# A change to a kernel

A Trainium2 kernel in raw Bass. Each change is traced through the code before it is run; then its result is given, and at the end why.

## The inputs

From the reference program:

~~~python
D_MODEL = 1024
BATCH = 1
SEQ = 1024
DEPTH = 1
DEC_BATCH = 8
DEC_SEQ = 16
PAST_LEN = 512
CHUNK = 64
N_MEM = 256
FOX_HEAD_DIM = 64
FOX_HEADS = D_MODEL // 128
FOX_WIDTH = FOX_HEADS * FOX_HEAD_DIM
POOL_WINDOWS = (2, 4, 8, 16)
POOL_GROUPS = 4
POOL_WIDTH = D_MODEL // 2
POOL_GROUP_DIM = POOL_WIDTH // POOL_GROUPS
POOL_HIST = 15
MEM_HEADS = 4
MEM_WIDTH = D_MODEL // 2
MEM_HEAD_DIM = MEM_WIDTH // MEM_HEADS
N_BRANCH = 3
D_FF = 4 * D_MODEL
Q_BLOCK = 128
EPS = 1e-6
FORGET_BIAS = 2.0
SPLIT_SIZES = (FOX_WIDTH, FOX_WIDTH, FOX_WIDTH, FOX_HEADS, POOL_WIDTH, MEM_WIDTH, N_BRANCH * D_MODEL)
IN_DIM = 3 * FOX_WIDTH + FOX_HEADS + POOL_WIDTH + MEM_WIDTH + N_BRANCH * D_MODEL
kernel_name = 'fox_pool_memory_hybrid_stream_step'
_drawn_inputs = setup_inputs
def setup_inputs(seed: int = 0) -> dict:
    key = jax.random.key(seed)
    ks = jax.random.split(key, 24)
    def nrm(k, shape, scale=1.0):
        return scale * jax.random.normal(k, shape, jnp.float32)
    D = D_MODEL
    return {
        'x_prompt': nrm(ks[0], (BATCH, SEQ, D)),
        'x_sample': nrm(ks[1], (DEC_BATCH, DEC_SEQ, D)),
        'mem_prompt': nrm(ks[2], (BATCH, N_MEM, D)),
        'cache_fox_k': nrm(ks[3], (DEPTH, DEC_BATCH, PAST_LEN, FOX_HEADS, FOX_HEAD_DIM)),
        'cache_fox_v': nrm(ks[4], (DEPTH, DEC_BATCH, PAST_LEN, FOX_HEADS, FOX_HEAD_DIM)),
        'cache_fox_logf': jax.nn.log_sigmoid(FORGET_BIAS + nrm(ks[5], (DEPTH, DEC_BATCH, PAST_LEN, FOX_HEADS), 0.5)),
        'cache_pool': nrm(ks[6], (DEPTH, DEC_BATCH, POOL_HIST, POOL_WIDTH)),
        'cache_mem_k': nrm(ks[7], (DEPTH, DEC_BATCH, N_MEM, MEM_HEADS, MEM_HEAD_DIM)),
        'cache_mem_v': nrm(ks[8], (DEPTH, DEC_BATCH, N_MEM, MEM_HEADS, MEM_HEAD_DIM)),
        'g_attn': 1.0 + nrm(ks[9], (DEPTH, D), 0.1),
        'w_in': nrm(ks[10], (DEPTH, D, IN_DIM), D ** -0.5),
        'b_f': FORGET_BIAS + nrm(ks[11], (DEPTH, FOX_HEADS), 0.1),
        'w_pool': nrm(ks[12], (DEPTH, POOL_GROUPS, POOL_GROUP_DIM, POOL_GROUP_DIM), POOL_GROUP_DIM ** -0.5),
        's_pool': 1.0 + nrm(ks[13], (DEPTH, POOL_WIDTH), 0.1),
        'g_mem': 1.0 + nrm(ks[14], (DEPTH, D), 0.1),
        'w_mkv': nrm(ks[15], (DEPTH, D, 2 * MEM_WIDTH), D ** -0.5),
        'w_br_fox': nrm(ks[16], (DEPTH, FOX_WIDTH, D), FOX_WIDTH ** -0.5),
        'w_br_pool': nrm(ks[17], (DEPTH, POOL_WIDTH, D), POOL_WIDTH ** -0.5),
        'w_br_mem': nrm(ks[18], (DEPTH, MEM_WIDTH, D), MEM_WIDTH ** -0.5),
        'w_out': nrm(ks[19], (DEPTH, D, D), D ** -0.5),
        'g_mlp': 1.0 + nrm(ks[20], (DEPTH, D), 0.1),
        'w_up': nrm(ks[21], (DEPTH, D, D_FF), D ** -0.5),
        'w_down': nrm(ks[22], (DEPTH, D_FF, D), D_FF ** -0.5),
        'g_final': 1.0 + nrm(ks[23], (D,), 0.1),
    }
def setup_inputs(seed=0):
    import zlib
    import numpy as np
    out = dict(_drawn_inputs(seed))
    spreads = {}
    factors = {}
    for name, (base, spread) in spreads.items():
        noise = np.random.default_rng([zlib.crc32(name.encode()), seed]).standard_normal(out[name].shape)
        drawn = base * np.exp(spread * noise) if base else spread * noise
        out[name] = __import__('jax').numpy.asarray(drawn.astype(out[name].dtype))
    for name, factor in factors.items():
        out[name] = (out[name] * factor).astype(out[name].dtype)
    return out
~~~

## The kernel

This version passes the check below. Parts that the changes do not touch are left out, as marked.

~~~python
from contextlib import ExitStack
from dataclasses import dataclass
import concourse.bass as bass
from concourse import mybir
ALU = mybir.AluOpType
ACT = mybir.ActivationFunctionType
F32 = mybir.dt.float32
F32R = mybir.dt.float32r
AX_X = mybir.AxisListType.X
P = 128
BIG = 2.0 ** 127
EPS = 1e-6
COMBOS = ((0, 0), (0, 1), (1, 0))
# ... lines 14 to 23 left out
def encoder_program(nc, x_prompt, x_sample, mem_prompt, cache_fox_k, cache_fox_v, cache_fox_logf, cache_pool,
# ... lines 25 to 29 left out
    SEQ = x_prompt.shape[1]
    NB, NQ = x_sample.shape[0], x_sample.shape[1]
    PAST = cache_fox_k.shape[2]
    FH, FD = cache_fox_k.shape[3], cache_fox_k.shape[4]
    MH, MD = cache_mem_k.shape[3], cache_mem_k.shape[4]
    NMEM = mem_prompt.shape[1]
# ... lines 36 to 39 left out
    KT = D // P
    BT = FW // P
    QT = SEQ // P
    NT = QT + 1
    T = NT * P
    TB = T // 3
    MT = NMEM // P
    ST = PAST // P
# ... lines 48 to 50 left out
    assert NB * NQ == P and FH * NQ == P and FW == PW == MH * MD == 512 and T == 3 * TB and SEQ == 1024
    C_F = 3 * FW
    C_U = C_F + FH
    C_QM = C_U + PW
# ... lines 55 to 60 stand in the diff
    wbr = [rows(w_br_fox), rows(w_br_pool), rows(w_br_mem)]
    xp_rows = x_prompt.rearrange("a (t p) d -> p (a t) d", p=P)
    xs_rows = x_sample.rearrange("b q d -> (b q) d")
# ... lines 64 to 67 left out
    vs_out = new_fox_v_s.rearrange("l b q h d -> (l b q) (h d)")
    mk_out = new_mem_k_p.rearrange("l a (t p) h d -> p (l a t) (h d)", p=P)
    mv_out = new_mem_v_p.rearrange("l a (t p) h d -> p (l a t) (h d)", p=P)
    negc_p = nc.dram_tensor("negc_prompt", (FH // 2, 2 * SEQ), F32, kind="Internal").ap()
# ... lines 72 to 80 left out
    def add(kind, i, j=0, src=None, kt=KT, blocks=3, halves=None, hi=0, c=-1):
        last = plan[-1] if plan else None
# ... lines 83 to 126 left out
    for it in range(NCH + 1):
# ... lines 128 to 137 left out
    at = {(s.kind, s.i, s.j): s for s in plan}
# ... lines 139 to 178 left out
    with ExitStack() as ctx:
        def sem(name):
            return ctx.enter_context(nc.semaphore(name))
        ps = ctx.enter_context(nc.psum_tensor("ps", [P, 8, 512], F32))
# ... lines 183 to 185 left out
        def tensor(name, shape, at, dt=F32):
            size = 4
            for n in shape[1:]:
                size *= n
            assert at % 32 == 0 and at + size <= SIZE, (name, at, size)
            return nc.alloc_sbuf_tensor_at(name, shape, dt, offset=BASE + at)
        def parts(name, shape, at):
            size = 4
            for n in shape[1:]:
                size *= n
            return [tensor(f"{name}_hi", shape, at, F32R), tensor(f"{name}_lo", shape, at + size, F32R)]
        A_AT, X_AT, W_AT = 0, 8 * KT * T, 8 * KT * T + 8 * BT * T
        C_AT = W_AT + 6 * 4 * KT * P
        A = parts("act", [P, KT, T], A_AT)
        X = parts("branch", [P, BT, T], X_AT)
        x_raw = tensor("branch_raw", [P, BT, T], X_AT + 4 * BT * T)
        w_raw = [tensor(f"w_raw{k}", [P, KT, P], W_AT + 4096 * k) for k in range(2)]
        W = [parts(f"w{k}", [P, KT, P], W_AT + 8192 + 8192 * k) for k in range(2)]
        ident = tensor("ident", [P, P], C_AT)
        kept = [tensor(f"negc_kept{k}", [P, P], C_AT + 512 + 512 * k) for k in range(2)]
        mask_new = tensor("mask_new", [P, NQ], C_AT + 1600)
        eps_t = tensor("eps_t", [P, 1], C_AT + 1664)
        s_col = tensor("s_col", [P, BT], C_AT + 1696)
        g_col = tensor("g_col", [P, KT], C_AT + 1728)
        cnt_col = tensor("cnt_col", [P, 16], C_AT + 1760)
# ... lines 211 to 216 stand in the diff
        x_in = [tensor(f"x_in{k}", [P, D], R_AT + 4096 * k) for k in range(4)]
        xs = [tensor(f"xs{k}", [P, D], R_AT + 16384 + 4096 * k) for k in range(3)]
        x_sq = tensor("x_sq", [P, D], R_AT + 28672)
        g_x = tensor("g_x", [P, D], R_AT + 32768)
        g_m = tensor("g_m", [P, D], R_AT + 36864)
        ME = [tensor(f"memn_{x}", [P, KT, NMEM], X_AT + 4 * T * (2 + BT * n), F32R) for n, x in enumerate(("hi", "lo"))]
        f_x, f_e, f_nl = [tensor(f"f_{n}", [FH, T], R2_AT + 4608 * k) for k, n in enumerate(("x", "e", "nl"))]
        f_zero = tensor("f_zero", [NB * FH, SEQ], R2_AT + 13824)
        f_c = tensor("f_c", [FH, SEQ], R2_AT + 17920)
# ... lines 226 to 247 left out
        fk = tensor("fox_k", [P, 2, SEQ], R2_AT + 16384, F32R)
# ... lines 249 to 254 left out
        kst = [tensor(f"kst{k}", [P, NMEM], R2_AT + 32768 + 1024 * k) for k in range(2)]
        QS = parts("qs", [P, BT, P], R3_AT + 5120)
        KS = parts("ks", [P, BT, P], R3_AT + 9216)
# ... lines 258 to 267 stand in the diff
        mv = parts("mem_v", [P, MT, 512], R_AT + 16384)
        mq_raw = [tensor(f"mem_q_raw{k}", [P, SEQ], R_AT + 24576 + 4096 * k) for k in range(2)]
        mq = [parts(f"mem_q{k}", [P, SEQ], R_AT + 32768 + 8192 * k) for k in range(2)]
        mp = [tensor(f"mem_p{k}", [P, NMEM], R_AT + (49152 + 1024 * k if k < 2 else 71680)) for k in range(3)]
        mpt = parts("mem_pt", [P, MT, 2 * P], R_AT + 51200)
        mo = [tensor(f"mem_o{k}", [P, SEQ], R_AT + 55296 + 4096 * k) for k in range(2)]
        mqs_raw = tensor("mqs_raw", [P, BT, P], R_AT + 63488)
# ... lines 275 to 281 stand in the diff
        gate1 = tensor("gate1", [P, T], R3_AT + 1536)
        gate2 = tensor("gate2", [P, T], R_AT + 4 * 7 * T)
        prod1 = [tensor(f"prod1{k}", [P, TB], R3_AT + 6144 + 1536 * k) for k in range(2)]
        prev = [tensor(f"prev{k}", [P, TB], R3_AT + 9216 + 1536 * k) for k in range(3)]
        M = parts("merge", [P, KT, T], R_AT)
        H = tensor("h", [P, KT, T], X_AT)
        E_AT = R_AT + 8 * KT * T
# ... lines 289 to 291 left out
        ones = tensor("ones", [P, P], E_AT + 16896)
# ... lines 293 to 314 left out
        fs = group("forget", "log", "turned", "tok", "cache_in", "new_in",
                   "cache_turned", "ext", "c", "cs", "c_stored", "stored", "b_in", "made")
        po = group("pool", "hist_in", "w_in", "w_hi", "w_lo", "hist_t", "clear", "u", "tail_t", "tail", "step",
                   "pooled", "d_hi", "d_lo", "stored", "mix", "mix_hi", "mix_lo")
        LOG = {n: i + 1 for i, n in enumerate(("sum", "neg", "exp", "plus", "ln", "logf", "neg_logf"))}
        tok_full = sem("tok_full")
        tok_stored = [sem(f"tok_stored{k}") for k in range(NTOK)]
        kst_stored = sem("kst_stored")
        at_s = group("at", "s_over", "s_read", "negmax", "exp", "recip", "p_ready", "t_over", "pt_hi", "pt_lo",
# ... lines 324 to 330 stand in the diff
        me = group("mem", "in", "hi", "lo", "q_in0", "q_in1", "q_hi", "q_lo")
        xr = group("refill", "in", "hi", "lo")
        ou = group("out", "xtok_in0", "xtok_in1", "turned", "x", "hg_hi", "hg_lo", "sq", "acc", "summed",
                   "rooted", "rstd")
        ff = group("ffn", "a", "hi", "lo")
        fin = group("fin", "turned", "h", "sq", "part", "root", "recip", "y")
        y_stored = [sem(f"y_stored{k}") for k in range(3)]
        lw = group("w_last", "in", "hi", "lo")
# ... lines 339 to 373 left out
        def split_hi(act, c):
# ... lines 375 to 380 left out
            nc.scalar.activation(W[c % 2][0][:, 0:kt, :], w_raw[c % 2][:, 0:kt, :], ACT.Copy).then_inc(w_hi, 1)
        def forget_hi(act):
            act.wait_ge(raw_full[0], 16)
            act.wait_ge(consts_made, 2)
            nc.scalar.activation(W[0][0][:, :, 0:FH], w_raw[0][:, :, 0:FH], ACT.Copy).then_inc(w_hi, 1)
        def forget_lo(dve):
            dve.wait_ge(w_hi, 1)
            nc.vector.tensor_tensor(W[0][0][:, :, F_LO:F_LO + FH], w_raw[0][:, :, 0:FH],
                                    W[0][0][:, :, 0:FH].bitcast(F32), ALU.subtract).then_inc(w_lo, 1)
        def split_lo(dve, c):
# ... lines 391 to 394 left out
            nc.vector.tensor_tensor(W[c % 2][1][:, 0:kt, :], w_raw[c % 2][:, 0:kt, :],
                                    W[c % 2][0][:, 0:kt, :].bitcast(F32), ALU.subtract).then_inc(w_lo, 1)
# ... lines 397 to 405 left out
        def place(u):
            c = query_tile(u) % 2 if u < UNITS else u % 2
            return slice(c * P, (c + 1) * P)
        def col(group_of, u):
            return group_of[u % 4]
        def turned_rows():
# ... lines 412 to 418 stand in the diff
            return u[:, 16 + SEQ:UW].rearrange("p (b t) -> p b t", b=NB)
        def mix_bank(n):
            return ps[:, (0, 1, 4)[n % 3], 0:TB]
        def norm_tile(t):
            if t < NT:
                return A, slice(t * P, (t + 1) * P), g_x, (xp_rows[:, t, :] if t < QT else xs_rows)
            return ME, slice((t - NT) * P, (t - NT + 1) * P), g_m, mem_rows[:, t - NT, :]
# ... lines 426 to 452 left out
        def _(sp):
# ... lines 454 to 479 left out
            sp.wait_ge(xn["turned"], NT + MT)
            sp.dma_start(p_hist[:], cache_pool.rearrange("l b j c -> (l b j) c")).then_inc(po["hist_in"], 16)
            sp.dma_start(wp_raw[:], w_pool.rearrange("l g c d -> c (l g) d")).then_inc(po["w_in"], 16)
            def forget(what):
                if what == "scan":
                    sp.wait_ge(fs["log"], LOG["neg_logf"])
                    for i in range(NB):
                        sp.dma_start(f_ext[i * FH:(i + 1) * FH, PAST:PAST + NQ],
                                     f_nl[:, SEQ + i * NQ:SEQ + (i + 1) * NQ]).then_inc(fs["new_in"], 16)
# ... lines 489 to 496 left out
                if what == "cs":
                    sp.wait_ge(fs["cs"], 1)
                    sp.dma_start(negc_s.rearrange("(r q) c -> r q c", q=NQ),
                                 f_cs[:].unsqueeze(1).broadcast_to([NB * FH, NQ, PAST + NQ])).then_inc(fs["c_stored"], 16)
            def load_negc(p):
# ... lines 502 to 506 left out
                for h in range(2):
                    sp.dma_start(negc[:, h, :], negc_p[p, h * SEQ:(h + 1) * SEQ].partition_broadcast(P)
# ... lines 509 to 513 left out
            def load_values(a, i):
                if a.base + i:
                    sp.wait_ge(sa["v_lo"], a.base + i)
# ... lines 517 to 524 stand in the diff
                sp.dma_start(sf["bias"][:], negc_s[i * FH * NQ:(i + 1) * FH * NQ, :]).then_inc(sa["bias_in"], 16)
            def fox(p, s):
                if s == 17 and p == BT - 1:
                    sp.wait_ge(at_s["t_over"], UNITS)
                    load_keys(samples[0], 0)
                if s == 18:
                    sp.wait_ge(at_s["o_done"], 8 * (p + 1))
                    sp.dma_start(o_fox[:, p, :], fo[:]).then_inc(at_s["o_stored"], 16)
                    if p == BT - 1:
                        sp.wait_ge(at_s["pv_over"], PAIRS)
# ... lines 535 to 537 left out
            def sample(k, s):
# ... lines 539 to 546 left out
                if a.new and s == 3 * NB - 3:
# ... lines 548 to 554 left out
                    for h in range(2):
                        sp.dma_start(mq_raw[h][:], mem_q[:, h, 0:SEQ]).then_inc(me[f"q_in{h}"], 16)
            def mem_parts():
                sp.wait_ge(sa["pv_over"], NB)
                sp.wait_ge(sa["v_lo"], NB)
                sp.dma_start(mqs_raw[:], mem_q[:, :, SEQ:T]).then_inc(me["in"], 16)
            def mem(s):
                if s % QT == 4 and s // QT + 2 < MH and s < M_UNITS:
                    h = s // QT + 2
                    sp.wait_ge(me["q_lo"], h - 1)
                    sp.dma_start(mq_raw[h % 2][:], mem_q[:, h, 0:SEQ]).then_inc(me[f"q_in{h % 2}"], 16)
                if s % QT == 2 and s > QT:
                    h = s // QT - 1
                    sp.wait_ge(at_s["o_done"], PAIRS + QT // 2 * (h + 1))
                    sp.dma_start(o_mem[:, h, :], mo[h % 2][:]).then_inc(at_s["o_stored"], 16)
                if s == 18:
                    sp.wait_ge(me["lo"], 3)
                    load_keys(samples[1], 0)
                    load_values(samples[1], 0)
            def refill(k):
# ... lines 575 to 577 left out
                for g in range(BT):
                    sp.dma_start(x_raw[:, g, 0:SEQ], (o_mem if k else o_fox)[:, g, :]).then_inc(xr["in"], 16)
# ... lines 580 to 599 left out
            def load_xtok(n):
# ... lines 601 to 604 left out
                cs = slice(n * P, (n + 1) * P)
                sp.dma_start(xtok[n % 2][:, 0:QT, :], xp_rows[:, :, cs]).then_inc(ou[f"xtok_in{n % 2}"], 16)
                sp.dma_start(xtok[n % 2][:, QT, :], xs_rows[:, cs]).then_inc(ou[f"xtok_in{n % 2}"], 16)
# ... lines 608 to 615 left out
            for s in plan[FIRST:]:
                for x in range(s.halves):
# ... lines 618 to 640 left out
                    if s.kind in ("memturn", "kturn", "vturn") or s.kind == "qm" and x % 2:
# ... lines 642 to 645 left out
                        cs = slice(s.i * P, (s.i + 1) * P)
                        if s.kind == "memturn":
                            cs = slice(s.i // 2 * P, (s.i // 2 + 1) * P)
                            sp.dma_start((mv_out if s.i % 2 else mk_out)[:, :, cs], buf[:, 0:MT, :]).then_inc(stored, 16)
                        elif s.kind == "qm":
                            sp.dma_start(mem_q[:, s.i, cols(j)], buf[:].rearrange("p t c -> p (t c)")).then_inc(stored, 16)
                        else:
                            big, rest = (kp_out, ks_out) if s.kind == "kturn" else (vp_out, vs_out)
                            tiles = min(3, QT - 3 * j)
                            sp.dma_start(big[:, 3 * j:3 * j + tiles, cs], buf[:, 0:tiles, :]).then_inc(stored, 16)
                            if j == 2:
                                sp.dma_start(rest[:, cs], buf[:, 2, :]).then_inc(stored, 16)
# ... lines 658 to 688 left out
        def _(pool):
# ... lines 690 to 744 left out
            for k in range(2):
                pool.wait_ge(prod_stored[k], 16 * 3 * KT // 2)
            pool.wait_ge(at_s["o_stored"], 16 * BT)
# ... lines 748 to 765 stand in the diff
                                        ALU.mult).then_inc(at_s["p_ready"], 1)
            pool.wait_ge(me["q_lo"], MH)
            nc.gpsimd.memset(ones[:], 1.0).then_inc(sa["ones"], 1)
        @block.tensor
        def _(pe):
# ... lines 771 to 797 left out
            pe.wait_ge(xn["done"], NT + MT)
            def forget(what):
# ... lines 800 to 806 left out
                pe.wait_ge(fs["cache_in"], 16 * ST)
# ... lines 808 to 835 left out
            def fox(p, s):
# ... lines 837 to 850 left out
                def values(u):
                    h, j = u // QT, (n + u) // 2
                    pe.wait_ge(at_s["pt_lo"], n + u + 1)
                    if j:
                        pe.wait_ge(at_s["o_done"], j)
                    blocks = max(query_tile(u - 1), query_tile(u)) + 1
                    for x in range(blocks):
                        lo = P if x == blocks - 1 else 0
# ... lines 859 to 862 left out
                    last.then_inc(at_s["pv_over"], 1)
# ... lines 864 to 872 left out
                if s >= 4 and s % 2 == 0:
                    if s == 4:
                        pe.wait_ge(at_s["v_lo"], 3 * (p + 1))
# ... lines 876 to 893 left out
            def sample(k, s):
                a, (i, part) = samples[k], divmod(s, 3)
                c, b = a.base + i, a.b
                def scores():
# ... lines 898 to 900 left out
                    if a.new:
                        pe.wait_ge(sa["k_new"], c + 1)
# ... lines 903 to 907 left out
                    if i >= 2:
                        pe.wait_ge(sa["o_done"], c - 1)
# ... lines 910 to 915 left out
                    for j in range(4):
                        pe.wait_ge(sa["kt_lo"], 4 * c + j + 1)
                        for n, (x, y) in enumerate(COMBOS):
                            first, end = j == 0 and n == 0, j == 3 and n == 2
                            stat = b["qpad"][x][:, j * P:(j + 1) * P]
                            for z in range(parts_of):
                                last = nc.tensor.matmul(ps[:, 2 + z, 0:w], stat, b["kt"][y][:, j, z * w:(z + 1) * w],
                                                        start=first, stop=end)
                    last.then_inc(sa["s_over"], 1)
                def values():
# ... lines 926 to 947 stand in the diff
                    pe.wait_ge(sa["p_ready"], c + 1)
                    if i:
                        pe.wait_ge(sa["om"], c)
                    elif a.new:
                        pe.wait_ge(at_s["o_done"], PAIRS)
                    else:
                        pe.wait_ge(at_s["o_done"], PAIRS + M_PAIRS)
                    for t in range(a.tiles):
                        last = nc.tensor.transpose(ps[:, 4, t * P:(t + 1) * P], b["p"][:, t * P:(t + 1) * P], ident[:])
                    if a.new:
# ... lines 958 to 974 left out
            def mem(s):
                def scores(u):
# ... lines 977 to 979 left out
                    if u == 0:
                        pe.wait_ge(me["lo"], 3)
# ... lines 982 to 987 left out
                def values(u):
                    h, j = u // QT, u // 2
                    pe.wait_ge(at_s["pt_lo"], UNITS + u + 1)
                    if j:
                        pe.wait_ge(at_s["o_done"], PAIRS + j)
                    else:
                        pe.wait_ge(sa["om"], NB)
# ... lines 995 to 999 left out
                    last.then_inc(at_s["pv_over"], 1)
# ... lines 1001 to 1019 left out
            def rstd_sums():
                pe.wait_ge(sa["ones"], 1)
# ... lines 1022 to 1135 left out
        def _(act):
# ... lines 1137 to 1191 left out
            def pool_hi(g):
                if g == 0:
                    act.wait_ge(po["w_in"], 16)
                    nc.scalar.activation(wp[0][:], wp_raw[:], ACT.Copy).then_inc(po["w_hi"], 1)
                act.wait_ge(po["pooled"], g + 1)
                nc.scalar.activation(X[0][:, g, :], pooled[:], ACT.Copy).then_inc(po["d_hi"], 1)
# ... lines 1198 to 1214 left out
            def turned_parts(u, dst, blocks):
                act.wait_ge(at_s["t_over"], u + 1)
                if u % 2 == 0 and u:
                    act.wait_ge(at_s["pv_over"], u // 2)
                nc.scalar.activation(dst[0][:, 0:blocks, place(u)], turned_tiles()[:, 0:blocks, :],
                                     ACT.Copy).then_inc(at_s["pt_hi"], 1)
            def fox(p, s):
# ... lines 1222 to 1226 left out
                if s >= 4 and s % 2 == 0:
                    h = (s - 3) // QT
                    r, other = slice(FD * h, FD * (h + 1)), slice(FD * (1 - h), FD * (2 - h))
                    act.wait_ge(at_s["pv_over"], (u - 3) // 2 + 1)
                    nc.scalar.activation(fot[r, :], ps[other, 4, 0:2 * P], ACT.Copy).then_inc(at_s["o_low"], 1)
# ... lines 1232 to 1235 left out
            def mem_parts():
                act.wait_ge(sa["ot_over"], NB)
                act.wait_ge(sa["v_lo"], NB)
                act.wait_ge(me["in"], 48)
                nc.scalar.activation(mk[0][:], mk_raw[:], ACT.Copy).then_inc(me["hi"], 1)
                queries_hi(0)
                nc.scalar.activation(mv[0][:], mv_raw[:], ACT.Copy).then_inc(me["hi"], 1)
                nc.scalar.activation(MQS[0][:], mqs_raw[:], ACT.Copy).then_inc(me["hi"], 1)
            def queries_hi(h):
# ... lines 1245 to 1247 left out
                nc.scalar.activation(mq[h % 2][0][:], mq_raw[h % 2][:], ACT.Copy).then_inc(me["q_hi"], 1)
# ... lines 1249 to 1258 left out
            def keys_hi(a, i, part):
                c = a.base + i
                if i == 0 and part == 0:
                    act.wait_ge(at_s["pv_over"], PAIRS if a.new else PAIRS + M_PAIRS)
                elif part == 0:
                    act.wait_ge(sa["s_over"], c)
                for j in (2 * part, 2 * part + 1):
                    act.wait_ge(sa["kt_over"], 4 * c + j + 1)
                    nc.scalar.activation(a.b["kt"][0][:, j, 0:a.tiles * P], ps[:, j % 2, 0:a.tiles * P],
                                         ACT.Copy).then_inc(sa["kt_hi"], 1)
            def sample(k, s):
                a, (i, part) = samples[k], divmod(s, 3)
                c, b = a.base + i, a.b
# ... lines 1272 to 1285 stand in the diff
                        nc.scalar.activation(p, p, ACT.Exp, bias=col(MX, c), scale=-1.0,
                                             accum_out=col(SUM, c)).then_inc(sa["exp"], 1)
                    else:
# ... lines 1289 to 1291 left out
                        nc.scalar.activation(p, ps[:, 2, 0:a.tiles * P], ACT.Exp, bias=col(NM, c), scale=M_SCALE,
                                             accum_out=col(SUM, c)).then_inc(sa["exp"], 1)
                    act.wait_ge(sa["recip"], c + 1)
                    nc.scalar.activation(p, p, ACT.Copy, scale=col(RC, c)).then_inc(sa["p_ready"], 1)
                elif part == 0:
# ... lines 1297 to 1306 stand in the diff
                    if i + 1 < NB:
                        keys_hi(a, i + 1, 0)
                    act.wait_ge(sa["v_in"], 16 * (c + 1))
                    if i:
                        act.wait_ge(sa["pv_over"], c)
                    nc.scalar.activation(b["v"][0][:], b["vraw"][:], ACT.Copy).then_inc(sa["v_hi"], 1)
                elif i + 1 < NB:
                    keys_hi(a, i + 1, 1)
            def refill(k, g):
                if g == 0:
                    act.wait_ge(xr["in"], 16 * BT * (k + 1))
                nc.scalar.activation(X[0][:, g, 0:SEQ], x_raw[:, g, 0:SEQ], ACT.Copy).then_inc(xr["hi"], 1)
                if k and g == BT - 1:
                    act.wait_ge(sa["o_done"], 2 * NB)
                    nc.scalar.activation(X[0][:, :, SEQ:T], sm["os"][:], ACT.Copy).then_inc(xr["hi"], 1)
# ... lines 1322 to 1326 left out
            def last_hi(q):
                act.wait_ge(lw["in"], 16)
                nc.scalar.activation(LW[0][:, :, last_piece(q)], last_raw[:, :, last_piece(q)], ACT.Copy).then_inc(lw["hi"], 1)
            def fin_rows(t):
# ... lines 1331 to 1333 left out
                nc.scalar.activation(y_h[t % 4][:], fin_banks(t).rearrange("p b c -> p (b c)"),
                                     ACT.Copy).then_inc(fin["h"], 1)
# ... lines 1336 to 1373 left out
            def leave(s, j):
# ... lines 1375 to 1394 left out
                if s.kind == "br":
                    if s.i == 2:
                        i = 3 * s.j + j
                        act.wait_ge(mg["added"], 3 * KT + i + 1)
                        nc.scalar.activation(M[0][:, s.j, cols(j)], prod1[i % 2][:], ACT.Copy, scale=0.5).then_inc(mg["hi"], 1)
# ... lines 1400 to 1405 left out
                if s.kind == "memkv":
# ... lines 1407 to 1410 left out
                    nc.scalar.activation(kst[s.i % 2][:], src[:, 0:NMEM], ACT.Copy).then_inc(free, 1)
# ... lines 1412 to 1492 left out
        def _(dve):
# ... lines 1494 to 1565 left out
            def pool_means(g):
# ... lines 1567 to 1596 left out
                nc.vector.tensor_tensor(pooled[:, 0:w], pooled[:, 0:w], raw[:, 16:16 + w],
                                        ALU.subtract).then_inc(po["pooled"], 1)
# ... lines 1599 to 1602 left out
                nc.vector.tensor_tensor(X[1][:, g, :], pooled[:], X[0][:, g, :].bitcast(F32),
                                        ALU.subtract).then_inc(po["d_lo"], 1)
            def mix(n):
                g, j = divmod(n, 3)
                dve.wait_ge(po["mix_hi"], n + 1)
                nc.vector.scalar_tensor_tensor(out=X[1][:, g, cols(j)], in0=mix_bank(n), scalar=s_col[:, g:g + 1],
                                               in1=X[0][:, g, cols(j)].bitcast(F32), op0=ALU.mult,
                                               op1=ALU.subtract).then_inc(po["mix_lo"], 1)
# ... lines 1611 to 1613 left out
            def turned_parts(u, dst, blocks):
                cs = place(u)
                dve.wait_ge(at_s["pt_hi"], u + 1)
                nc.vector.tensor_tensor(dst[1][:, 0:blocks, cs], turned_tiles()[:, 0:blocks, :],
                                        dst[0][:, 0:blocks, cs].bitcast(F32), ALU.subtract).then_inc(at_s["pt_lo"], 1)
            def fox(p, s):
# ... lines 1620 to 1637 left out
                if s >= 4 and s % 2 == 0:
# ... lines 1639 to 1644 left out
                    nc.vector.tensor_tensor(fo[r, i * P:(i + 2) * P], ps[r, 4, 0:2 * P], fot[r, :],
                                            ALU.add).then_inc(at_s["o_done"], 1)
            def mem_parts():
                for n, (dst, src) in enumerate(((mk, mk_raw), (mv, mv_raw), (MQS, mqs_raw))):
                    dve.wait_ge(me["hi"], n + 1)
                    nc.vector.tensor_tensor(dst[1][:], src[:], dst[0][:].bitcast(F32), ALU.subtract).then_inc(me["lo"], 1)
                    if n == 0:
                        queries_lo(0)
            def queries_lo(h):
                dve.wait_ge(me["q_hi"], h + 1)
                nc.vector.tensor_tensor(mq[h % 2][1][:], mq_raw[h % 2][:], mq[h % 2][0][:].bitcast(F32),
                                        ALU.subtract).then_inc(me["q_lo"], 1)
            def mem(s):
# ... lines 1658 to 1667 left out
                if s >= 4 and s % 2 == 0:
                    h, i = divmod(s - 3, QT)
                    j = (s - 3) // 2
                    dve.wait_ge(at_s["pv_over"], PAIRS + j + 1)
                    if h >= 2 and i == 1:
                        dve.wait_ge(at_s["o_stored"], 16 * (BT + h - 1))
                    nc.vector.tensor_copy(mo[h % 2][:, (i - 1) * P:(i + 1) * P],
                                          ps[:, 4, 0:2 * P]).then_inc(at_s["o_done"], 1)
                if s % QT == 2 and s // QT + 1 < MH:
                    queries_lo(s // QT + 1)
            def keys_lo(a, i, part):
                c = a.base + i
                for j in (2 * part, 2 * part + 1):
                    dve.wait_ge(sa["kt_hi"], 4 * c + j + 1)
                    nc.vector.tensor_tensor(a.b["kt"][1][:, j, 0:a.tiles * P], ps[:, j % 2, 0:a.tiles * P],
                                            a.b["kt"][0][:, j, 0:a.tiles * P].bitcast(F32),
                                            ALU.subtract).then_inc(sa["kt_lo"], 1)
            def queries(a, i):
# ... lines 1686 to 1688 left out
                for x in range(2):
                    w = P + NQ * per
                    for h in range(per):
                        r = slice(P // per * h, P // per * (h + 1))
# ... lines 1693 to 1695 left out
            def first(k, part):
                a = samples[k]
                if part == 0:
                    dve.wait_ge(at_s["pv_over"], PAIRS + M_PAIRS * k)
                    for n in range(2):
                        if a.new:
# ... lines 1702 to 1710 stand in the diff
                    dve.wait_ge(sa["q_clear"], k + 1)
                    queries(a, 0)
            def sample(k, s):
                a, (i, part) = samples[k], divmod(s, 3)
                c, b = a.base + i, a.b
                def masked_out():
                    dve.wait_ge(sa["pv_over"], c)
                    if c >= 2:
# ... lines 1719 to 1731 stand in the diff
                    nc.vector.tensor_tensor(new, new, mask_new[:], ALU.add).then_inc(sa["masked"], 1)
                    dve.wait_ge(sa["masked"], c + 1)
                    dve.wait_ge(sa["s_over"], c + 1)
# ... lines 1735 to 1738 left out
                    nc.vector.tensor_tensor_reduce(out=b["p"][:].rearrange(two, a=2), in0=ps[:, 2:4, 0:a.width() // 2],
                                                   in1=b["bias"][:].rearrange(two, a=2), scale=-1.0, scalar=3.0e38,
                                                   op0=ALU.add, op1=ALU.min,
                                                   accum_out=col(MX, c)).then_inc(sa["s_read"], 1)
                elif part == 0 and i < NB:
                    dve.wait_ge(sa["s_over"], c + 1)
                    nc.vector.tensor_reduce(col(MX, c), ps[:, 2, 0:a.tiles * P], AX_X, ALU.max).then_inc(sa["max"], 1)
# ... lines 1746 to 1750 left out
                if part == 0 and i:
                    masked_out()
                if part == 0 and i == NB:
# ... lines 1754 to 1765 stand in the diff
                    if i + 1 < NB:
                        keys_lo(a, i + 1, 0)
                        queries(a, i + 1)
                elif part == 2:
                    if i + 1 < NB:
                        keys_lo(a, i + 1, 1)
                    dve.wait_ge(sa["v_hi"], c + 1)
                    nc.vector.tensor_tensor(b["v"][1][:], b["vraw"][:], b["v"][0][:].bitcast(F32),
                                            ALU.subtract).then_inc(sa["v_lo"], 1)
            def refill(k, g):
                n = k * BT + g + 1
                dve.wait_ge(xr["hi"], n)
                nc.vector.tensor_tensor(X[1][:, g, 0:SEQ], x_raw[:, g, 0:SEQ], X[0][:, g, 0:SEQ].bitcast(F32),
                                        ALU.subtract).then_inc(xr["lo"], 1)
                if k and g == BT - 1:
                    dve.wait_ge(xr["hi"], n + 1)
                    nc.vector.tensor_tensor(X[1][:, :, SEQ:T], sm["os"][:], X[0][:, :, SEQ:T].bitcast(F32),
                                            ALU.subtract).then_inc(xr["lo"], 1)
# ... lines 1784 to 1787 left out
            def last_lo(q):
                dve.wait_ge(lw["hi"], q + 1)
                nc.vector.tensor_tensor(LW[1][:, :, last_piece(q)], last_raw[:, :, last_piece(q)],
                                        LW[0][:, :, last_piece(q)].bitcast(F32), ALU.subtract).then_inc(lw["lo"], 1)
            def fin_add(s):
# ... lines 1793 to 1797 left out
                nc.vector.tensor_tensor(half, bank(s.b), half, ALU.add).then_inc(bank_free[s.b % 3], 1)
# ... lines 1799 to 1833 left out
            def values_lo(s, j):
                n, w = tok_use(s.kind, s.i, j), min(3, QT - 3 * j)
                dve.wait_ge(ev_hi, s.e + j + 1)
                nc.vector.tensor_tensor(fv[:, 3 * j:3 * j + w, 1:3, :],
                                        tok[tok_buf(n)][:, 0:w, :].rearrange("p t (h c) -> p t h c", c=FD),
                                        fv[:, 3 * j:3 * j + w, 0:4:3, :].bitcast(F32),
                                        ALU.subtract).then_inc(at_s["v_lo"], 1)
            def leave(s, j):
# ... lines 1842 to 1844 left out
                if s.kind in ("q", "k"):
                    dst, rest, scale = (fq, QS, FD ** -0.5) if s.kind == "q" else (fk, KS, 1.0)
                    dve.wait_ge(ev_hi, s.e + j + 1)
                    high, low = dst if s.kind == "q" else (dst, dst)
# ... lines 1849 to 1970 left out
~~~

## The check

Each version is built for the chip and then run in the instruction-level simulator with its race detector on. The run must end, and the outputs must be finite and agree with the reference within bounds. A version can fail by a data race, a semaphore race, a deadlock, NaN or inf, wrong values, a read of memory that it has not written, or a refusal by the build. The simulator fills memory that was never written with NaN and refuses most reads of bytes that still belong to an earlier tile.

## Change 1, to the kernel above

~~~diff
--- before.py
+++ after.py
@@ -55,6 +55,7 @@
     C_G = C_QM + MH * MD
     LAST = SEQ - 2 * TB
     F_LO = 32
+    V_LO = 32
     NTOK = 5
     rows = lambda w: w.rearrange("a (k p) n -> p (a k) n", p=P)
     win, wmkv, wout, wup, wdown = rows(w_in), rows(w_mkv), rows(w_out), rows(w_up), rows(w_down)
@@ -211,6 +212,7 @@
         small = tensor("small", [P, 20], C_AT + 1824)
         MX, NM, SUM, RC = [[small[:, 4 * i + k:4 * i + k + 1] for k in range(4)] for i in range(4)]
         PAD = small[:, 16:17]
+        o_part = tensor("o_part", [P, 4, NQ], C_AT + 1920)
         R_AT = C_AT + 2176
         R2_AT = R_AT + 44544
         R3_AT = R_AT + 76800
@@ -258,10 +260,11 @@
         sf = dict(kraw=tensor("foxs_kraw", [P, ST, 512], R_AT), kt=parts("foxs_kt", [P, 4, ST * P + NQ], R_AT + 8192),
                   qpad=parts("foxs_qpad", [P, 4 * (P + 2 * NQ)], R_AT + 25088),
                   bias=tensor("foxs_bias", [P, PAST + NQ], R_AT + 30208), om=tensor("foxs_om", [P, 512], R_AT + 32768),
-                  pt=parts("foxs_pt", [P, ST + 1, P], R_AT + 36864),
+                  pt=tensor("foxs_pt", [P, ST + 1, 2, 2, P // 2], R_AT + 36864, F32R),
                   p=tensor("foxs_p", [P, PAST + NQ], R_AT + 41984),
-                  vnraw=tensor("foxs_vnraw", [NQ, 512], R_AT + 46144), v=parts("foxs_v", [P, ST, 512], R_AT + 48256),
-                  vraw=tensor("foxs_vraw", [P, ST, 512], R_AT + 64640), vn=parts("foxs_vn", [P, 512], R_AT + 72832))
+                  vnraw=tensor("foxs_vnraw", [V_LO + NQ, 512], R_AT + 46144), v=parts("foxs_v", [P, ST, 512], R_AT + 48256),
+                  vraw=tensor("foxs_vraw", [P, ST, 512], R_AT + 64640), vn=tensor("foxs_vn", [P, 512], R_AT + 72832, F32R),
+                  vnh=tensor("foxs_vnh", [V_LO + NQ, 512], R_AT + 74880, F32R))
         mk_raw = tensor("mem_k_raw", [P, MH, NMEM], R_AT)
         mv_raw = tensor("mem_v_raw", [P, MT, 512], R_AT + 4096)
         mk = parts("mem_k", [P, MH, NMEM], R_AT + 8192)
@@ -275,7 +278,8 @@
         MQS = parts("mqs", [P, BT, P], R_AT + 65536)
         sm = dict(kraw=tensor("mems_kraw", [P, MT, 512], R_AT), vraw=tensor("mems_vraw", [P, MT, 512], R_AT + 4096),
                   kt=parts("mems_kt", [P, 4, MT * P], R_AT + 8192), v=parts("mems_v", [P, MT, 512], R_AT + 16384),
-                  p=tensor("mems_p", [P, MT * P], R_AT + 24576), pt=parts("mems_pt", [P, MT, P], R_AT + 25600),
+                  p=tensor("mems_p", [P, MT * P], R_AT + 24576),
+                  pt=tensor("mems_pt", [P, MT, 1, 2, P // 2], R_AT + 25600, F32R),
                   om=tensor("mems_om", [P, 512], R_AT + 27648),
                   os=tensor("mems_os", [P, 4, P], R_AT + 69632),
                   qpad=parts("mems_qpad", [P, 4 * (P + NQ)], R_AT + 31744))
@@ -324,7 +328,7 @@
                      "pv_over", "o_low", "o_done", "negc_in0", "negc_in1", "v_lo", "masked", "o_stored")
         sa = group("sample", "k_in", "v_in", "vn_in", "bias_in", "q_clear", "q_pad", "kt_over", "kt_hi", "kt_lo",
                    "s_over", "masked", "s_read", "negmax", "exp", "recip", "p_ready", "pt_over", "pt_hi", "pt_lo",
-                   "v_hi", "v_lo", "pv_over", "om", "ot_over", "o_hi", "o_done", "ones", "max", "k_new", "vn")
+                   "v_hi", "v_lo", "pv_over", "om", "ot_over", "o_part", "o_sum", "o_hi", "o_done", "ones", "max", "k_new", "vn")
         mg = group("merge", "added", "hi", "lo")
         prod_stored = [sem(f"prod_stored{k}") for k in range(2)]
         prev_in = [sem(f"prev_in{k}") for k in range(3)]
@@ -412,7 +416,15 @@
             return ps[:, 2, :].rearrange("p (j w) -> p j w", w=P)
         def own_block(h):
             r = slice(FD * h, FD * (h + 1))
-            return r, turned_rows()[r, :, h * NQ:(h + 1) * NQ]
+            return [(r, turned_rows()[r, :, lo + h * NQ:lo + (h + 1) * NQ]) for lo in (0, P // 2)]
+        def p_parts(a, x):
+            return a.b["pt"][:, 0:a.tiles, :, x, :]
+        def p_turned(a):
+            w = P if a.new else P // 2
+            return ps[:, 4, 0:a.tiles * P].rearrange("p (t q) -> p t q", q=P)[:, :, 0:w].rearrange(
+                "p t (g c) -> p t g c", c=P // 2)
+        def new_turned():
+            return ps[0:NQ, 3, P:2 * P].rearrange("p (g c) -> p g c", c=P // 2)
         def turned_tiles():
             return ps[:, 2:4, :].rearrange("p a (x q) -> p (a x) q", q=P)
         def pooled_view(u):
@@ -517,8 +529,9 @@
                 sp.dma_start(a.b["vraw"][:], a.vd[i]).then_inc(sa["v_in"], 16)
                 if a.new:
                     if i:
-                        sp.wait_ge(sa["vn"], 2 * i)
-                    sp.dma_start(sf["vnraw"][:], vs_out[i * NQ:(i + 1) * NQ, :]).then_inc(sa["vn_in"], 16)
+                        sp.wait_ge(sa["vn"], 3 * i)
+                    for lo in (0, V_LO):
+                        sp.dma_start(sf["vnraw"][lo:lo + NQ, :], vs_out[i * NQ:(i + 1) * NQ, :]).then_inc(sa["vn_in"], 16)
             def load_bias(i):
                 if i:
                     sp.wait_ge(sa["s_read"], i)
@@ -748,18 +761,23 @@
             for i in range(NB):
                 if i:
                     pool.wait_ge(sa["s_over"], i)
+                    pool.wait_ge(sa["vn"], 3 * i)
                 for x in range(2):
                     last = nc.gpsimd.tensor_copy(sf["kt"][x][:, :, ST * P:ST * P + NQ],
                                                  KS[x][:, :, i * NQ:(i + 1) * NQ].bitcast(F32))
                 last.then_inc(sa["k_new"], 1)
                 pool.wait_ge(sa["q_clear"], 1)
-                pool.wait_ge(sa["vn_in"], 16 * (i + 1))
+                pool.wait_ge(sa["vn_in"], 32 * (i + 1))
+                pool.wait_ge(sa["k_new"], i + 1)
                 if i:
                     pool.wait_ge(sa["pv_over"], i)
-                new, high = sf["vnraw"], sf["vn"][0][0:NQ, :]
-                nc.gpsimd.tensor_copy(high, new[:]).then_inc(sa["vn"], 1)
-                pool.wait_ge(sa["vn"], 2 * i + 1)
-                nc.gpsimd.tensor_tensor(sf["vn"][1][0:NQ, :], new[:], high.bitcast(F32), ALU.subtract).then_inc(sa["vn"], 1)
+                new, low = sf["vnraw"], slice(V_LO, V_LO + NQ)
+                nc.gpsimd.tensor_copy(sf["vnh"][low, :], new[low, :]).then_inc(sa["vn"], 1)
+                pool.wait_ge(sa["vn"], 3 * i + 1)
+                nc.gpsimd.tensor_copy(sf["vn"][0:NQ, :], new[0:NQ, :]).then_inc(sa["vn"], 1)
+                pool.wait_ge(sa["vn"], 3 * i + 2)
+                nc.gpsimd.tensor_tensor(sf["vn"][low, :], new[low, :], sf["vnh"][low, :].bitcast(F32),
+                                        ALU.subtract).then_inc(sa["vn"], 1)
             for u in range(M_UNITS):
                 pool.wait_ge(at_s["recip"], UNITS + u + 1)
                 nc.gpsimd.tensor_scalar(mp[u % 3][:], mp[u % 3][:], col(RC, UNITS + u), None,
@@ -926,22 +944,26 @@
                     pe.wait_ge(sa["pt_lo"], c)
                     pe.wait_ge(sa["v_lo"], c)
                     if a.new:
-                        pe.wait_ge(sa["vn"], 2 * c)
-                    for n, (x, y) in enumerate(COMBOS):
+                        pe.wait_ge(sa["vn"], 3 * c)
+                    groups = 2 if a.new else 1
+                    w = 512 // groups
+                    for g in range(groups):
+                        cs = slice(g * w, (g + 1) * w)
                         for t in range(a.tiles):
-                            end = n == 2 and t == a.tiles - 1 and not a.new
-                            last = nc.tensor.matmul(ps[:, 4, :], b["pt"][x][:, t, :], b["v"][y][:, t, :],
-                                                    start=(n == 0 and t == 0), stop=end)
+                            for y in range(2):
+                                last = nc.tensor.matmul(ps[:, 4, cs], b["pt"][:, t, g, :, :], b["v"][y][:, t, cs],
+                                                        start=(t == 0 and y == 0),
+                                                        stop=(t == a.tiles - 1 and y == 1 and not a.new))
                         if a.new:
-                            last = nc.tensor.matmul(ps[:, 4, :], b["pt"][x][:, a.tiles, :], b["vn"][y][:],
-                                                    start=False, stop=(n == 2))
+                            last = nc.tensor.matmul(ps[:, 4, cs], b["pt"][:, a.tiles, g, :, :], b["vn"][:, cs],
+                                                    start=False, stop=True)
                     last.then_inc(sa["pv_over"], 1)
                 def turned_out():
                     pe.wait_ge(sa["om"], c)
                     if i < NB:
                         pe.wait_ge(sa["s_read" if a.new else "exp"], c + 1)
                     for j in range(4):
-                        lo = j * (P - NQ * a.heads // 4)
+                        lo = j * P - (j % 2 * 2 * NQ if a.new else j * NQ)
                         last = nc.tensor.transpose(ps[:, 2, lo:lo + P], b["om"][:, j * P:(j + 1) * P], ident[:])
                     last.then_inc(sa["ot_over"], 1)
                 def turn():
@@ -1272,14 +1294,19 @@
                 p = b["p"][:, 0:a.width()]
                 def out():
                     act.wait_ge(sa["ot_over"], c)
+                    if c >= 2:
+                        act.wait_ge(sa["o_done"], c - 1)
                     if a.new:
                         for h in range(2):
-                            r, src = own_block(h)
-                            last = nc.scalar.activation(X[0][r, :, SEQ + (i - 1) * NQ:SEQ + i * NQ], src, ACT.Copy)
-                        last.then_inc(sa["o_hi"], 1)
+                            r, src = own_block(h)[1]
+                            last = nc.scalar.activation(o_part[r, :, :], src, ACT.Copy)
+                        last.then_inc(sa["o_part"], 1)
+                        act.wait_ge(sa["o_sum"], c)
+                        nc.scalar.activation(X[0][:, :, SEQ + (i - 1) * NQ:SEQ + i * NQ], o_part[:],
+                                             ACT.Copy).then_inc(sa["o_hi"], 1)
                     else:
-                        nc.scalar.activation(b["os"][:, :, (i - 1) * NQ:i * NQ], turned_rows()[:, :, 0:NQ],
-                                             ACT.Copy).then_inc(sa["o_done"], 1)
+                        nc.scalar.activation(o_part[:], turned_rows()[:, :, P // 2:P // 2 + NQ],
+                                             ACT.Copy).then_inc(sa["o_part"], 1)
                 if part == 0 and i < NB:
                     if a.new:
                         act.wait_ge(sa["s_read"], c + 1)
@@ -1297,10 +1324,10 @@
                     out()
                 elif part == 1:
                     act.wait_ge(sa["pt_over"], c + 1)
-                    last = nc.scalar.activation(b["pt"][0][:, 0:a.tiles, :],
-                                                ps[:, 4, 0:a.tiles * P].rearrange("p (t q) -> p t q", q=P), ACT.Copy)
+                    last = nc.scalar.activation(p_parts(a, 0), p_turned(a), ACT.Copy)
                     if a.new:
-                        last = nc.scalar.activation(b["pt"][0][0:NQ, a.tiles, :], ps[0:NQ, 3, P:2 * P], ACT.Copy)
+                        for lo in (0, V_LO):
+                            last = nc.scalar.activation(b["pt"][lo:lo + NQ, a.tiles, :, 0, :], new_turned(), ACT.Copy)
                     last.then_inc(sa["pt_hi"], 1)
                     if i:
                         out()
@@ -1702,9 +1729,9 @@
                             dve.wait_ge(prod_stored[n], 16 * 3 * KT // 2)
                     for x in range(2):
                         last = nc.vector.memset(a.b["qpad"][x][:].bitcast(F32), 0.0)
-                        if a.new:
-                            nc.vector.memset(a.b["vn"][x][:].bitcast(F32), 0.0)
-                            last = nc.vector.memset(a.b["pt"][x][:, a.tiles, :].bitcast(F32), 0.0)
+                    if a.new:
+                        nc.vector.memset(a.b["vn"][:].bitcast(F32), 0.0)
+                        last = nc.vector.memset(a.b["pt"][:, a.tiles, :, :, :].bitcast(F32), 0.0)
                     last.then_inc(sa["q_clear"], 1)
                 keys_lo(a, 0, part)
                 if part == 1:
@@ -1719,13 +1746,19 @@
                         dve.wait_ge(sa["ot_over"], c - 1)
                     nc.vector.tensor_copy(b["om"][:], ps[:, 4, :]).then_inc(sa["om"], 1)
                 def out():
+                    dve.wait_ge(sa["o_part"], c)
                     if a.new:
+                        for h in range(2):
+                            r, src = own_block(h)[0]
+                            last = nc.vector.tensor_tensor(o_part[r, :, :], src, o_part[r, :, :], ALU.add)
+                        last.then_inc(sa["o_sum"], 1)
                         dve.wait_ge(sa["o_hi"], c)
                         cs = slice(SEQ + (i - 1) * NQ, SEQ + i * NQ)
-                        for h in range(2):
-                            r, src = own_block(h)
-                            last = nc.vector.tensor_tensor(X[1][r, :, cs], src, X[0][r, :, cs].bitcast(F32), ALU.subtract)
-                        last.then_inc(sa["o_done"], 1)
+                        nc.vector.tensor_tensor(X[1][:, :, cs], o_part[:], X[0][:, :, cs].bitcast(F32),
+                                                ALU.subtract).then_inc(sa["o_done"], 1)
+                    else:
+                        nc.vector.tensor_tensor(b["os"][:, :, (i - 1) * NQ:i * NQ], turned_rows()[:, :, 0:NQ],
+                                                o_part[:], ALU.add).then_inc(sa["o_done"], 1)
                 if part == 0 and i < NB and a.new:
                     dve.wait_ge(sa["bias_in"], 16 * (c + 1))
                     new = b["bias"][:, a.tiles * P:a.width()]
@@ -1754,12 +1787,11 @@
                     out()
                 elif part == 1:
                     dve.wait_ge(sa["pt_hi"], c + 1)
-                    last = nc.vector.tensor_tensor(b["pt"][1][:, 0:a.tiles, :],
-                                                   ps[:, 4, 0:a.tiles * P].rearrange("p (t q) -> p t q", q=P),
-                                                   b["pt"][0][:, 0:a.tiles, :].bitcast(F32), ALU.subtract)
+                    last = nc.vector.tensor_tensor(p_parts(a, 1), p_turned(a), p_parts(a, 0).bitcast(F32), ALU.subtract)
                     if a.new:
-                        last = nc.vector.tensor_tensor(b["pt"][1][0:NQ, a.tiles, :], ps[0:NQ, 3, P:2 * P],
-                                                       b["pt"][0][0:NQ, a.tiles, :].bitcast(F32), ALU.subtract)
+                        for lo in (0, V_LO):
+                            last = nc.vector.tensor_tensor(b["pt"][lo:lo + NQ, a.tiles, :, 1, :], new_turned(),
+                                                           b["pt"][0:NQ, a.tiles, :, 0, :].bitcast(F32), ALU.subtract)
                     last.then_inc(sa["pt_lo"], 1)
                     if i:
                         out()
~~~

### Trace

**1. The hunks.**
- `V_LO = 32`: new partition offset.
- `o_part` [P,4,NQ] at `C_AT + 1920`.
- `sf`: `pt` becomes one F32R tensor [P,5,2,2,64]; `vnraw` grows to 48 partitions; `vn` becomes one tensor; `vnh` is new.
- `sm["pt"]` becomes [P,2,1,2,64].
- Semaphores `o_part`, `o_sum` added.
- `own_block` returns two blocks; `p_parts`, `p_turned`, `new_turned` are views of `pt` and banks 4 and 3.
- `load_values`: two `vnraw` DMAs, wait on `vn` at `3 * i`.
- Pool: three `vn` instructions, new waits.
- PE `values`: groups, new start flags in bank 4; `turned_out`: new `lo` in bank 2.
- ACT `out` and `pt` high parts.
- DVE memsets, `out`, `pt` low parts.

**2. Space.** `o_part` is 4·16·4 = 256 bytes: 1920 to 2176, ending at `R_AT`; `small` ends at 1904. `sf["pt"]` is 5·256·4 = 5120: 36864 to 41984, where `p` starts. `vn` 72832 to 74880, `vnh` 74880 to 76928, the span of the old pair. `sm["pt"]` is 2048: 25600 to 27648. Nothing overlaps anew.

**3. Counts on `vn` and `vn_in`.** Pool raises `vn` three times a trip: 3 after i=0, 24 after i=7. SP waits `3 * i`; PE waits `3 * c` for sample c−1, which is trip c−1 complete. The two DMAs share `vn_in`. Pool waits `32 * (i + 1)`, the full sum. Can trip i+1 fill that count early? Its DMAs issue only after `sp.wait_ge(sa["vn"], 3 * i)` with the next i, which needs Pool past the wait. The count is exact.

**4. Pool ordering and first reads.** `vnh[32:48]` is written by the first copy and read by the subtraction after `wait_ge(sa["vn"], 3 * i + 2)`. The next trip rewrites it after `wait_ge(sa["vn"], 3 * i)`. Both inputs of the subtraction start at partition 32. `vn` rows outside 0:16 and 32:48 are zeroed by the memset before `q_clear`, which Pool waits for. Rewrites of `vn` follow `pv_over >= i`.

**5. Arithmetic of the new-token tile.** `pt[:, 4, g]` has high P in columns 0:64 and low P in 64:128, on rows 0:16 and again on rows 32:48. `vn` has high V on rows 0:16 and low V on 32:48. Output partitions 0:64 get hiP·(hiV+loV); partitions 64:128 get loP·(hiV+loV). The other rows are zero on both sides. ACT reads `ps[0:NQ, 3]` and writes partitions 32:48. DVE reads PSUM at partition 0 and SBUF at partition 0 and writes at 32; only one input is in SBUF, so the two-quadrant hang condition is not met. The Trainium skill, page "VectorE: DVE Perf Modes", models an output start quadrant apart from the input's as a held instruction, not as an error.

**6. Two groups in bank 4.** For fox: g=0 writes columns 0:256, starts at t=0,y=0, runs 8 matmuls plus the new tile. g=1 then starts at columns 256:512. Does the second start damage the first group? The Trainium skill, page "PSUM — Partial Sum Buffer", states that a first matmul clears the written-bits of the whole bank but not the data, and that matmuls complete in program order. Group 0 has no matmul after that start, so its sums stand. Both groups end with `stop=True`. For mem: one group, 512 columns, stop at t=1,y=1. The stationary operand `pt[:, t, g, :, :]` is 128 contiguous columns given as two dims; legal as an access pattern along the partition.

**7. Fox index walk.** Rows of P are h·16+q; group g holds heads 4g to 4g+3, matching V columns g·256 onward. Transpose j takes `om` columns j·128 to j·128+128, heads 2j and 2j+1, local heads 2(j%2)+h. Their high results sit at transposed columns (j%2)·32 + h·16, low results 64 further. `lo` is 0, 96, 256, 352 for j=0..3. For j=1: 96+32 = 128, so high at 128+h·16, low at 192+h·16. For j=3: 352+32 = 384. The definition of `turned_rows` shows `ps[:, 2, :]` cut in 128s, so `own_block` reads j·128 + {0,64} + h·16: the same places. Does a later transpose overwrite what an earlier one needs? j=0 needs 0:32 and 64:96; j=1 writes from 96. j=2 needs 256:288 and 320:352; j=3 writes 352:480, and its last needed column is 384+96 = 480. All fit.

**8. Mem index walk.** Four heads give 64 rows, the 64 columns `p_turned` takes. `lo` is 0, 112, 224, 336. Head j high lies at lo + 16j = 128j, low at 128j+64. j=0 needs up to 80, j=1 writes from 112; j=1 needs up to 208, j=2 writes from 224; j=2 up to 336, j=3 from 336; j=3 needs up to 464 and writes to 464. Every read column is written.

**9. The `o_part` handshake.** For c=1: ACT waits `ot_over >= 1`, copies low blocks from bank 2, raises `o_part` to 1. DVE waits for it, adds the high blocks, raises `o_sum`; ACT writes `X[0]`, raises `o_hi`; DVE writes `X[1]`, raises `o_done`. ACT and DVE reads of bank 2 alternate by semaphore. For c=2 ACT waits `o_done >= 1` before rewriting `o_part`. Fox runs c=1..8; with the mem base of 8, c=9..16, and `o_part`, `o_done` continue unbroken: c=9 waits 8, and `o_done` ends at 16, the `2 * NB` of `refill`. The increment sits on the h=1 instruction only; ACT and DVE queues are strict FIFO by the PSUM page. The two h instructions touch disjoint partitions.

**10. Deadlock on the new ACT wait.** ACT in part 1 raises `pt_hi` before `out()`, then blocks on `o_sum`. DVE in part 1 needs only `pt_hi` and then `o_part`, both raised earlier on ACT. At i = NB both engines call `out()` in part 0, DVE after `masked_out()`, which yields `om` for `turned_out`. In the mem phase `o_done` now comes from DVE, whose `out()` is called at the same points and waits only on `o_part`. No cycle appears.

**11. Bank 2 reuse.** The last reader of bank 2 is now DVE. In mem, `o_done` follows that read. In fox, the read precedes `o_sum`, `o_hi`, `o_done`. The printed PE wait `o_done >= c - 1` in `scores` covers it: at i=2 the output counted 1 was read in part 1 of i=1... scores(i=2) at c=2 needs `o_done >= 1`, which is that output. Other PE lines of `sample` are left out. The last mem output is consumed after `o_done >= 2 * NB`.

**12. `pt` rewrites.** ACT writes high columns after `pt_over >= c + 1`; `turn` waits `om >= c`, which follows `pv_over >= c`, so PE has finished reading `pt`. DVE writes interleaved but disjoint low columns after `pt_hi`; PE reads after `pt_lo`. The second DVE instruction rereads rows 0:16 high, which neither DVE instruction writes. The memset of tile 4 precedes `q_clear`, upstream of scores.

**13. Weighing.** No certain fault was found. The riskiest new access is ACT's rewrite of `o_part`, closed by `act.wait_ge(sa["o_done"], c - 1)`; next is the second start in bank 4, closed by the group order. Residual risk lies in the partition-shifted writes and the two-dim stationary operand at build. The version is expected to pass.

Verdict before the run: it passes the check (chance of passing: 72 in 100).

### Result

The version passed the check. It also gave the right result on a Trainium2 chip.

## Why change 1 passed

A near version failed with a data race:

~~~text
RaceCondition: Serialization hazard (Pool instruction with Q7 core 2 reading SBUF partitions 32-47 then Pool instruction with Q7 core 0 reading SBUF partitions 32-47): the earlier instruction is Pool instruction #218 and engine Pool is only synchronized with Pool instructions through #216 when the current instruction issues; two Q7 cores both reading, or both writing, the same 16 SBUF partitions at the same time can corrupt data and hang the Pool engine (seen on trn2 hardware). Make the Pool engine wait for the earlier instruction's completion before it issues the current one.
Earlier instruction:
[cut]
~~~

From that version to this one:

~~~diff
--- before.py
+++ after.py
@@ -762,4 +762,5 @@
                 if i:
                     pool.wait_ge(sa["s_over"], i)
+                    pool.wait_ge(sa["vn"], 3 * i)
                 for x in range(2):
                     last = nc.gpsimd.tensor_copy(sf["kt"][x][:, :, ST * P:ST * P + NQ],
@@ -768,8 +769,10 @@
                 pool.wait_ge(sa["q_clear"], 1)
                 pool.wait_ge(sa["vn_in"], 32 * (i + 1))
+                pool.wait_ge(sa["k_new"], i + 1)
                 if i:
                     pool.wait_ge(sa["pv_over"], i)
                 new, low = sf["vnraw"], slice(V_LO, V_LO + NQ)
                 nc.gpsimd.tensor_copy(sf["vnh"][low, :], new[low, :]).then_inc(sa["vn"], 1)
+                pool.wait_ge(sa["vn"], 3 * i + 1)
                 nc.gpsimd.tensor_copy(sf["vn"][0:NQ, :], new[0:NQ, :]).then_inc(sa["vn"], 1)
                 pool.wait_ge(sa["vn"], 3 * i + 2)
~~~

The weak place was the Pool loop. The change adds instructions on partitions 32:48 only (`low = slice(V_LO, V_LO + NQ)`) beside copies over all 128 partitions. The deciding rule comes from the message: two Q7 cores both reading, or both writing, the same 16 SBUF partitions at once can corrupt data and hang Pool, so the later instruction must wait for the earlier one's completion. On trn2 this has been seen to corrupt data and hang the engine, as the message says; the near version was not run on a chip. The Trainium skill, page "GPSIMD Engine Reference", states that consecutive Pool instructions are no barrier between cores.

The message names no lines. Likely the earlier instruction is the `kt` copy of `KS[x]`, where core 2 reads 32-47, and the later one is the copy into `sf["vnh"][low, :]`. `pool.wait_ge(sa["k_new"], i + 1)` separates them. `pool.wait_ge(sa["vn"], 3 * i)` holds the next trip's `kt` copies behind the subtraction, and `pool.wait_ge(sa["vn"], 3 * i + 1)` separates the `vnh` and `vn` copies. Each wait removed alone: not run. The original kernel lacked these waits but used rows `0:NQ` only, which likely kept each core on its own partitions.

The trace in hindsight. No step reached the real risk: the conflict between Q7 cores on partitions 32-47. Step 4 came nearest. It quoted `3 * i` and `3 * i + 2` as data ordering for `vnh`, never mentioned the `k_new` or `3 * i + 1` waits, and step 13 ranked `o_part` riskiest. Step 2 is false on `sm["pt"]`: [P,2,1,2,64] takes 1024 bytes, 25600 to 26624, not 2048; it still ends below `om`. Step 5 misstates the page it cites: the model compares an output's start quadrant with that of the last output into the same memory, not with the instruction's own input. Neither slip changes the verdict. Steps 9 and 11 rested partly on left-out lines: the mem base of 8 and PE's `sample`. Step 5 rested on a model of held instructions, step 6 on assumed legality. The build and the chip result settle both open doubts: partition-shifted writes and the two-dim stationary operand.

To carry over. When a change adds a Pool instruction on a partition range that does not start at 0, check its neighbours on the Pool queue, even those touching other tensors.
